# A change to a kernel

A Trainium2 kernel in raw Bass for eight cores. Each change is traced through the code before it is run; then its result is given, and at the end why.

## The inputs

From the reference program:

~~~python
D_MODEL = 2048
BATCH = 8
SEQ = 2048
DEPTH = 1
CHUNK = 64
N_META = 16
E_CONV = D_MODEL // 2
E_SSM = D_MODEL // 2
CONV_WIDTH = 31
SSM_GROUP = 16
SSM_STATE = 64
N_SSM_GROUPS = E_SSM // SSM_GROUP
NORM_EPS = 1e-6
LN_EPS = 1e-5
DT_MIN = 1e-3
DT_MAX = 1e-1
IN_SPLITS = (E_CONV, E_CONV, E_CONV, E_SSM, E_SSM, D_MODEL, D_MODEL)
IN_WIDTH = sum(IN_SPLITS)
kernel_name = "gated_conformer_s5_hybrid_block"
def setup_inputs(seed: int = 0) -> dict:
    key = jax.random.key(seed)
    ks = jax.random.split(key, 24)
    f32 = jnp.float32
    nrm = lambda k, shape, scale: jax.random.normal(k, shape, f32) * scale
    n_idx = jnp.arange(SSM_STATE, dtype=f32)
    lam_re = -0.5 + 0.01 * jax.random.normal(ks[10], (N_SSM_GROUPS, SSM_STATE), f32)
    lam_im = math.pi * n_idx[None, :] + 0.01 * jax.random.normal(ks[11], (N_SSM_GROUPS, SSM_STATE), f32)
    log_step = jax.random.uniform(ks[12], (N_SSM_GROUPS,), f32,
                                  math.log(DT_MIN), math.log(DT_MAX))
    return {
        "x": nrm(ks[0], (BATCH, SEQ, D_MODEL), 1.0),
        "meta": nrm(ks[1], (N_META, D_MODEL), 1.0),
        "norm_g": 1.0 + nrm(ks[2], (D_MODEL,), 0.01),
        "w_in": nrm(ks[3], (D_MODEL, IN_WIDTH), D_MODEL ** -0.5),
        "b_gate": nrm(ks[4], (2 * D_MODEL,), 0.01),
        "dw_w": nrm(ks[5], (CONV_WIDTH, 1, E_CONV), CONV_WIDTH ** -0.5),
        "dw_b": nrm(ks[6], (E_CONV,), 0.01),
        "ln_g": 1.0 + nrm(ks[7], (E_CONV,), 0.01),
        "ln_b": nrm(ks[8], (E_CONV,), 0.01),
        "w_conv": nrm(ks[9], (E_CONV, D_MODEL), E_CONV ** -0.5),
        "lam_re": lam_re,
        "lam_im": lam_im,
        "log_step": log_step,
        "b_re": nrm(ks[13], (N_SSM_GROUPS, SSM_STATE, SSM_GROUP), (2 * SSM_GROUP) ** -0.5),
        "b_im": nrm(ks[14], (N_SSM_GROUPS, SSM_STATE, SSM_GROUP), (2 * SSM_GROUP) ** -0.5),
        "c_re": nrm(ks[15], (N_SSM_GROUPS, SSM_GROUP, SSM_STATE), (2 * SSM_STATE) ** -0.5),
        "c_im": nrm(ks[16], (N_SSM_GROUPS, SSM_GROUP, SSM_STATE), (2 * SSM_STATE) ** -0.5),
        "d_skip": nrm(ks[17], (E_SSM,), 1.0),
        "w_glu": nrm(ks[18], (E_SSM, E_SSM), E_SSM ** -0.5),
        "b_glu": nrm(ks[19], (E_SSM,), 0.01),
        "w_ssm": nrm(ks[20], (E_SSM, D_MODEL), E_SSM ** -0.5),
        "w_out": nrm(ks[21], (D_MODEL, D_MODEL), D_MODEL ** -0.5),
        "final_g": 1.0 + nrm(ks[22], (D_MODEL,), 0.01),
    }
~~~

## The kernel

This version passes the check below. Parts that the changes do not touch are left out, as marked.

~~~python
import math
from contextlib import ExitStack
import numpy as np
import concourse.bass as bass
import concourse.mybir as mybir
from concourse.bass_utils import run_bass_kernel_spmd
F32 = mybir.dt.float32
BF16 = mybir.dt.bfloat16
I32 = mybir.dt.int32
AF = mybir.ActivationFunctionType
ALU = mybir.AluOpType
D = 2048
SEQ = 2048
NM = 16
NCORES = 8
E = 1024
NORM_EPS = 1e-6
LN_EPS = 1e-5
MAGIC = 12582912.0
PI = math.pi
TWO_PI = 2.0 * math.pi
C_V, C_G, C_ZC, C_U, C_ZS, C_GLC, C_GLS = 0, 1024, 2048, 3072, 4096, 5120, 7168
NTILE = 16
NCH = 258
BASE = 16512
TOP = 229368
# ... lines 27 to 31 left out
PRW = 312
class Src:
    def __init__(self, sem, step):
        self.sem, self.step, self.count = sem, step, 0
        self.snap = {}
def _mx(dst, more):
    for k, v in more.items():
        if dst.get(k, 0) < v:
            dst[k] = v
class Buf:
    def __init__(self, home=None, lo=0, hi=0):
        self.home, self.lo, self.hi = home, lo, hi
        self.w, self.r, self.p = {}, {}, {}
        self.on = home is None
        self.dead = False
class Sched:
    def __init__(self):
        self.eng = {}
        self.live = []
    def add_engine(self, name, sem):
        self.eng[name] = dict(src=Src(sem, 1), insts=[], known={})
    def touch(self, b):
        if b.on:
            assert not b.dead, b.home
            return
        b.on = True
        for o in self.live:
            if o.home != b.home and o.lo < b.hi and b.lo < o.hi:
                _mx(b.p, o.w)
                _mx(b.p, o.r)
                _mx(b.p, o.p)
                o.dead = True
        self.live.append(b)
    def op(self, eng, fn, r=(), w=(), a=(), signal=True, src=None, after=()):
        En = self.eng[eng]
        s = src if src is not None else En["src"]
        need = {}
        for b in r:
            self.touch(b)
            _mx(need, b.w if b.w else b.p)
        for b in w:
            self.touch(b)
            _mx(need, b.w)
            _mx(need, b.r)
            _mx(need, b.p)
        for b in a:
            self.touch(b)
            if b.r:
                _mx(b.p, b.w)
                _mx(b.p, b.r)
                b.w, b.r = {}, {}
            _mx(need, b.p)
        for ds, v in after:
            if need.get(ds, 0) < v:
                need[ds] = v
        kn = En["known"]
        waits = []
        for ds, v in sorted(need.items(), key=lambda t: -t[1]):
            if eng == "pe" and ds is En["src"]:
                continue
            if kn.get(ds, 0) >= v:
                continue
            waits.append((ds, v))
        out = []
        for ds, v in waits:
            if kn.get(ds, 0) >= v:
                continue
            out.append((ds.sem, v))
            _mx(kn, ds.snap.get(v, {}))
            kn[ds] = v
        if signal:
            s.count += s.step
            n = s.count
            s.snap[n] = dict(kn)
            if s is En["src"]:
                s.snap[n][s] = n
            sig = (s.sem, s.step)
        else:
            n = s.count + s.step
            sig = None
        En["insts"].append((out, fn, sig))
        for b in r:
            if b.r.get(s, 0) < n:
                b.r[s] = n
        for b in w:
            b.w = {s: n}
            b.p = {s: n}
            b.r = {}
        for b in a:
            if b.w.get(s, 0) < n:
                b.w[s] = n
        return (s, n)
    def wait_all(self, eng, events):
        En = self.eng[eng]
        En["insts"].append(([(s.sem, n) for s, n in events], None, None))
    def emit(self, name, e):
        for waits, fn, sig in self.eng[name]["insts"]:
            for sem, v in waits:
                e.wait_ge(sem, v)
            if fn is None:
                continue
            ins = fn(e)
            if sig is not None:
                ins.then_inc(sig[0], sig[1])
def build():
    nc = bass.Bass("TRN2", target_bir_lowering=False)
    S = Sched()
    def din(name, shape):
        return nc.dram_tensor(name, list(shape), F32, kind="ExternalInput").ap()
# ... lines 141 to 156 left out
    out = nc.dram_tensor("out", [SEQ, D], F32, kind="ExternalOutput").ap()
    scr = nc.dram_tensor("gscr", [20, 128, 2048], BF16).ap()
    wo_b = nc.dram_tensor("wob", [4, 128, 16, 512], BF16).ap()
    wm_b = nc.dram_tensor("wmb", [20, 128, 8, 128], BF16).ap()
# ... lines 161 to 163 left out
    out_t = out.rearrange("(c t) d -> t c d", t=16)
    es = ExitStack()
    with es:
        def sem(name):
            return es.enter_context(nc.semaphore(name))
        for n in ("pe", "act", "dve", "pool", "sp"):
            S.add_engine(n, sem("s_" + n))
        nsrc = [0]
        def dsrc():
            nsrc[0] += 1
            return Src(sem(f"d{nsrc[0]}"), 16)
        esz = {F32: 4, I32: 4, BF16: 2}
        nt = [0]
        class T:
            def __init__(self, name, shape, dt, off):
                nb = esz[dt]
                for s_ in shape[1:]:
                    nb *= s_
                assert off % 32 == 0 and off >= BASE and off + nb <= TOP, (name, off, nb)
                nt[0] += 1
                self.name = f"{name}_{nt[0]}"
                h = nc.alloc_sbuf_tensor_at(self.name, list(shape), dt, offset=off)
                self.ap = h[tuple(slice(None) for _ in shape)]
                self.lo, self.hi = off, off + nb
            def buf(self, lo=None, hi=None):
                return Buf(self.name, self.lo if lo is None else self.lo + lo,
                           self.hi if hi is None else self.lo + hi)
        pst = [es.enter_context(nc.psum_tensor(f"ps{i}", [128, 1024], F32)) for i in range(4)]
        ps2 = [t[:, :] for t in pst]
        ps = [ps2[j // 2][:, (j % 2) * 512:(j % 2 + 1) * 512] for j in range(8)]
        PB = [Buf() for _ in range(8)]
        def act(out_, in_, func, bias=0.0, scale=1.0, accum=None, r=(), w=(), a=()):
            if accum is None:
                return S.op("act", lambda e: e.activation(out=out_, in_=in_, func=func, bias=bias, scale=scale),
                            r, w, a)
            return S.op("act", lambda e: e.activation(out=out_, in_=in_, func=func, bias=bias, scale=scale,
                                                      accum_out=accum), r, w, a)
        def tt(out_, in0, in1, op, r=(), w=(), a=(), eng="dve"):
            return S.op(eng, lambda e: e.tensor_tensor(out=out_, in0=in0, in1=in1, op=op), r, w, a)
        def ts(out_, in0, s1, s2, op0, op1=None, r=(), w=(), a=(), eng="dve"):
            if op1 is None:
                return S.op(eng, lambda e: e.tensor_scalar(out=out_, in0=in0, scalar1=s1, scalar2=None, op0=op0),
                            r, w, a)
            return S.op(eng, lambda e: e.tensor_scalar(out=out_, in0=in0, scalar1=s1, scalar2=s2, op0=op0,
                                                       op1=op1), r, w, a)
        def stt(out_, in0, scalar, in1, op0, op1, r=(), w=(), a=()):
            return S.op("dve", lambda e: e.scalar_tensor_tensor(out=out_, in0=in0, scalar=scalar, in1=in1,
                                                                op0=op0, op1=op1), r, w, a)
        def cp(eng, out_, in_, r=(), w=(), a=()):
            if eng == "act":
                return S.op("act", lambda e: e.copy(out=out_, in_=in_), r, w, a)
            return S.op(eng, lambda e: e.tensor_copy(out=out_, in_=in_), r, w, a)
        def recip(out_, in_, r=(), w=(), a=()):
            return S.op("dve", lambda e: e.reciprocal(out=out_, in_=in_), r, w, a)
        def mm(out_, lhsT, rhs, start, stop, r=(), w=(), signal=False):
            return S.op("pe", lambda e: e.matmul(out_, lhsT, rhs, start=start, stop=stop), r, w, signal=signal)
        def tr(out_, in_, idn, r=(), w=(), signal=False):
            return S.op("pe", lambda e: e.transpose(out_, in_, idn), r, w, signal=signal)
        def dma(q, out_, in_, src, r=(), w=(), a=(), after=()):
            return S.op(q, lambda e: e.dma_start(out=out_, in_=in_), r, w, a, src=src, after=after)
        coff = [CONST0]
        def const(name, shape, dt):
            nb = esz[dt]
            for s_ in shape[1:]:
                nb *= s_
            t = T(name, shape, dt, coff[0])
            coff[0] += (nb + 31) // 32 * 32
            assert coff[0] <= XM0
            return t, t.buf()
# ... lines 233 to 250 left out
        SSQ, _ = const("ssq", [128, 18], F32)
        RST, _ = const("rst", [128, 18], F32)
        SQ4, _ = const("sq4", [128, 4], F32)
        HPI, HPIb = const("hpi", [128, 1], F32)
        LWOFF = coff[0]
        LW = T("lw", [128, 4, 8, 64], F32, LWOFF)
# ... lines 257 to 259 left out
        XM = T("xm", [128, 4, 16, 512], BF16, XM0)
        XMB = [XM.buf((j // 4) * 16384, (j // 4 + 1) * 16384) for j in range(NTILE)]
        XMM = T("xmm", [128, 16, 16], BF16, XM0 + 65536)
        XMMb = XMM.buf()
        U = T("u", [128, 64, 2, 8, 16], BF16, US0)
        UB = [U.buf(q * 2048, (q + 1) * 2048) for q in range(16)]
        YS = T("ys", [128, 8, 2048], BF16, US0)
        YSB = [[YS.buf(b * 4096 + n * 1024, b * 4096 + n * 1024 + 1024) for n in range(4)] for b in range(8)]
        PT = [T(f"pt{i}", [128, 16, 64], F32, D0 + 4096 * i) for i in range(4)]
        PTb = [t.buf() for t in PT]
        WU = [T(f"wu{i}", [128, 16, 512], BF16, D0 + 16384 + 16384 * i) for i in range(2)]
        WUB = [[t.buf(4096 * c, 4096 * c + 4096) for c in range(4)] for t in WU]
        XS = [T(f"xs{i}", [128, 2048], BF16, D0 + 49152 + 4096 * i) for i in range(2)]
        XSb = [t.buf() for t in XS]
        GF = T("gf", [128, 2048], F32, D0 + 57344)
        GFb = GF.buf()
        UM = T("um", [16, 1024], BF16, D0 + 65536)
        UMb = UM.buf()
        UT = T("ut", [128, 32, 16], F32, D0 + 65536 + 2048)
        UTb = UT.buf()
        XT = [T(f"xt{i}", [128, 2048], F32, D0 + 69632 + 8192 * i) for i in range(3)]
        XTb = [t.buf() for t in XT]
        XTs = [dsrc() for _ in range(3)]
        SMP = T("smp", [128, 16, 64], F32, D0 + 94208)
        SMPb = SMP.buf()
        WUs = [[dsrc() for _ in range(4)] for _ in range(2)]
        io = SMP.ap.rearrange("p a b -> p (a b)")[:, 0:256]
        S.op("pool", lambda e: e.iota(io[:, 0:240], [[1, 240]], base=0, channel_multiplier=-1,
                                      allow_small_or_imprecise_dtypes=True), w=(SMPb,))
        ts(IDP.ap, io[:, 0:240], 0.0, None, ALU.is_equal, r=(SMPb,), w=(IDPb,))
        seq = list(range(6)) + ["m"] + list(range(6, NTILE))
        NSEQ = len(seq)
        def load_x(i, after=()):
            if i >= NSEQ:
                return None
            t = seq[i]
            sl = i % 3
            if t == "m":
                return dma("sp", XT[sl].ap[0:16, :], meta, XTs[sl], w=(XTb[sl],))
            return dma("sp", XT[sl].ap, x_t[t], XTs[sl], w=(XTb[sl],), after=after)
        def load_wu(i, c, after=()):
            dma("pool", WU[i].ap[:, 4 * c:4 * c + 4, :], wu_d[i][:, 4 * c:4 * c + 4, :], WUs[i][c],
                w=(WUB[i][c],), after=after)
        G1R = T("g1r", [1, 2048], F32, D0)
        G1Rb = G1R.buf()
        ON1 = T("on1", [1, 128], F32, D0 + 8192)
        ON1b = ON1.buf()
        S.op("dve", lambda e: e.memset(ON1.ap, 1.0), w=(ON1b,))
        dma("sp", G1R.ap, norm_g.unsqueeze(0), dsrc(), w=(G1Rb,))
        ev_x = {0: load_x(0)}
        for c in range(4):
            load_wu(0, c)
        ev_x[1] = load_x(1)
        ev_x[2] = load_x(2, (ev_x[0],))
        dma("sp", PRM.ap, prm_d, dsrc(), w=(PRMb,))
        for n in range(4):
            mm(ps[n], ON1.ap, G1R.ap[:, n * 512:(n + 1) * 512], True, True, r=(ON1b, G1Rb), w=(PB[n],), signal=True)
        cp("act", GF.ap[:, 0:1024], ps2[0], r=(PB[0], PB[1]), a=(GFb,))
        cp("dve", GF.ap[:, 1024:2048], ps2[1], r=(PB[2], PB[3]), a=(GFb,))
        STB = [Buf() for _ in range(18)]
        def norm(i):
            t = seq[i]
            n = 16 if t == "m" else 128
            xt, xs = XT[i % 3].ap[0:n, :], XS[i % 2].ap[0:n, :]
            bx, bs = XTb[i % 3], XSb[i % 2]
            q, rr = SSQ.ap[0:n, i:i + 1], RST.ap[0:n, i:i + 1]
            act(xs, xt, AF.Square, accum=q, r=(bx,), w=(bs, STB[i]))
            act(q, q, AF.Sqrt, bias=NORM_EPS, scale=1.0 / D, r=(STB[i],), w=(STB[i],))
            recip(rr, q, r=(STB[i],), w=(STB[i],))
            stt(xs, xt, rr, GF.ap[0:n, :], ALU.mult, ALU.mult, r=(bx, GFb, STB[i]), w=(bs,))
        tb = [0]
        def trans(i):
            t = seq[i]
            xs, bs = XS[i % 2], XSb[i % 2]
            if t == "m":
                bk = tb[0] % 4
                tb[0] += 1
                pT = ps[bk].bitcast(BF16)
                for k in range(16):
                    tr(pT[:, k * 16:k * 16 + 16], xs.ap[0:16, k * 128:(k + 1) * 128], ident[0:16, 0:16],
                       r=(bs, IDPb), w=(PB[bk],), signal=(k == 15))
                cp("dve", XMM.ap, pT[:, 0:256].rearrange("p (k t) -> p k t", k=16), r=(PB[bk],), w=(XMMb,))
                return
            for h in range(2):
                bk = tb[0] % 4
                tb[0] += 1
                pT = ps[bk].bitcast(BF16)
                for k8 in range(8):
                    k = 8 * h + k8
                    tr(pT[:, k8 * 128:(k8 + 1) * 128], xs.ap[:, k * 128:(k + 1) * 128], ident,
                       r=(bs, IDPb), w=(PB[bk],), signal=(k8 == 7))
                cp("dve" if h == 0 else "act",
                   XM.ap[:, t // 4, 8 * h:8 * h + 8, (t % 4) * 128:(t % 4 + 1) * 128],
                   pT.rearrange("p (k t) -> p k t", k=8), r=(PB[bk],), a=(XMB[t],))
        def xmt(j, k):
            return XM.ap[:, j // 4, k, (j % 4) * 128:(j % 4 + 1) * 128]
        ub = [0]
        def uproj(i, nb):
            t = seq[i]
            bk = 4 + ub[0] % 4
            ub[0] += 1
            n = 16 if t == "m" else 128
            for k in range(16):
                mm(ps[bk][0:n, :], XMM.ap[:, k, :] if t == "m" else xmt(t, k), WU[nb].ap[:, k, :], k == 0, k == 15,
                   r=(XMMb if t == "m" else XMB[t], WUB[nb][k // 4]), w=(PB[bk],), signal=(k == 15))
            if t == "m":
                cp("act", UM.ap[:, nb * 512:(nb + 1) * 512], ps[bk][0:16, :], r=(PB[bk],), a=(UMb,))
                return
            act(U.ap[:, nb * 32:(nb + 1) * 32, t // 8, t % 8, :],
                ps[bk].rearrange("p (g h) -> p g h", h=16), AF.Copy,
                r=(PB[bk],), a=tuple(UB[nb * 8:nb * 8 + 8]))
        def umeta():
            for par in range(2):
                for nb in range(2):
                    bk = 4 + ub[0] % 4
                    ub[0] += 1
                    mm(ps[bk], SEL8.ap[:, par, :], UM.ap[:, nb * 512:(nb + 1) * 512], True, True,
                       r=(SEL8b, UMb), w=(PB[bk],), signal=True)
                    tt(UT.ap, ps[bk].rearrange("p (g h) -> p g h", h=16),
                       MK16.ap.unsqueeze(1).broadcast_to([128, 32, 16]), ALU.mult, r=(PB[bk], MK16b), w=(UTb,))
                    S.op("dve", lambda e, nb=nb, par=par: e.tensor_reduce(
                        out=UTR.ap[:, nb * 32:(nb + 1) * 32, par], in_=UT.ap, axis=mybir.AxisListType.X,
                        op=ALU.add), r=(UTb,), a=(UTRb,))
            cp("dve", UGM.ap, UTR.ap, r=(UTRb,), w=(UGMb,))
        UTR = T("utr", [128, 64, 2], F32, D0 + 94208 + 3584)
        UTRb = UTR.buf()
        assert D0 + 94208 + 3584 + 512 <= TOP
        def consts():
            def iota(ap, pat, base, cm, b, dt_ok=True):
                S.op("pool", lambda e: e.iota(ap, pat, base=base, channel_multiplier=cm,
                                              allow_small_or_imprecise_dtypes=True), w=(b,))
            iota(IOT.ap, [[1, NCH]], 0, 0, IOTb)
            iota(JJ.ap[:, 0:8], [[-1, 8]], 7, 0, JJb)
            iota(JJ.ap[:, 8:16], [[1, 8]], 1, 0, JJb)
            S.op("pool", lambda e: e.memset(HPI.ap, PI / 2.0), w=(HPIb,))
            v = io[:, 0:128]
            iota(v, [[1, 128]], 0, -1, SMPb)
# ... lines 397 to 416 left out
        def params():
            P = PRM.ap
            lre, lim, stp = P[:, 0:64], P[:, 64:128], P[:, 128:192]
            sm = [SMP.ap[:, i, :] for i in range(14)]
            R = (SMPb, PRMb)
            W = (SMPb,)
            are, th, t1, omf, den, nr, cr, ci, t2 = sm[4:13]
            def frac(dst, srcap):
                ts(t1, srcap, MAGIC, MAGIC, ALU.add, ALU.subtract, r=R, w=W)
                tt(dst, srcap, t1, ALU.subtract, r=R, w=W)
# ... lines 427 to 456 left out
            RT = (SMPb, PRMb, bt_, bn)
# ... lines 458 to 491 left out
        WR = [T(f"wr{i}", [128, 16, 128], BF16, D0 + 4096 * i) for i in range(4)]
        WRb = [t.buf() for t in WR]
        WRs = [dsrc() for _ in range(4)]
        GST = [T(f"gst{i}", [128, 2048], BF16, D0 + 16384 + 4096 * i) for i in range(2)]
        GSTb = [t.buf() for t in GST]
        GSTs = [dsrc() for _ in range(2)]
        YST = [T(f"yst{i}", [128, 2, 8, 128], BF16, D0 + 24576 + 4096 * i) for i in range(2)]
        YSTb = [[t.buf(0, 2048), t.buf(2048, 4096)] for t in YST]
        DD = [T(f"dd{i}", [128, 4, 2, 2, 128], BF16, D0 + 32768 + 4096 * i) for i in range(2)]
        DDb = [t.buf() for t in DD]
        PQ = [T(f"pq{i}", [128, 2, NCH], F32, D0 + 40960 + 2080 * i) for i in range(2)]
        PQb = [t.buf() for t in PQ]
        ZZ = [T(f"zz{i}", [128, NCH], F32, D0 + 45120 + 1056 * i) for i in range(2)]
        ZZb = [t.buf() for t in ZZ]
        SS = [T(f"ss{i}", [128, NCH], F32, D0 + 47232 + 1056 * i) for i in range(2)]
        SSb = [t.buf() for t in SS]
        UGo = (D0 + 90592, D0 + 49344)
        UG = [T(f"ug{i}", [128, 4, 2, 129], BF16, UGo[i]) for i in range(2)]
# ... lines 510 to 523 left out
        CS = [T(f"cs{i}", [128, 4, 2, NCH], F32, CSo[i]) for i in range(2)]
        CSb = [t.buf() for t in CS]
        BCT = [T(f"bct{i}", [128, 4, 4, 16], F32, D0 + 92704 + 1024 * i) for i in range(4)]
        BCTb = [t.buf() for t in BCT]
        BCTs = [dsrc() for _ in range(4)]
        MT = [T(f"mt{i}", [128, 4, 8, 16], F32, D0 + 67648 + 2048 * i) for i in range(4)]
        MTb = [t.buf() for t in MT]
# ... lines 531 to 535 left out
        NG = len(gate_m)
        SCRb = [Buf() for _ in range(NG)]
        scr_slot = {gm[0]: i for i, gm in enumerate(gate_m)}
        def load_gate_w(i):
            if i < NG:
                dma("pool", WR[i % 4].ap, wm_d[gate_m[i][0]], WRs[i % 4], w=(WRb[i % 4],))
        pj = [0]
        def gate_unit(i, n):
# ... lines 544 to 549 left out
            for k in range(16):
                mm(ps[bk], WR[sl].ap[:, k, :], XM.ap[:, n, k, :], k == 0, k == 15,
                   r=(WRb[sl],) + tuple(XMB[4 * n:4 * n + 4]), w=(PB[bk],), signal=(k == 15))
                if k == 7:
                    yield
# ... lines 555 to 558 left out
        def gate_halves():
            for i in range(NG):
                for n in range(4):
                    yield from gate_unit(i, n)
                    yield
        fill = gate_halves()
        def pump(n):
            for _ in range(n):
                next(fill, None)
        mb = [0]
        def misc():
            bk = 6 + mb[0] % 2
            mb[0] += 1
            return bk
        def load_bc(q):
            if q < 16:
                dma("sp", BCT[q % 4].ap, bc_d[:, 4 * q:4 * q + 4], BCTs[q % 4], w=(BCTb[q % 4],))
        def lwv(i, q):
            return LW.ap[:, i, :, 4 * q:4 * q + 4].rearrange("p t g -> p g t").unsqueeze(3).broadcast_to(
                [128, 4, 8, 16])
        def bcv(i, q):
            return BCT[q % 4].ap[:, :, i, :].unsqueeze(2).broadcast_to([128, 4, 8, 16])
        def prep_wt(q):
            s = q % 2
            tt(MT[0].ap, lwv(0, q), bcv(0, q), ALU.mult, r=(LWb, BCTb[q % 4]), w=(MTb[0],))
            tt(MT[1].ap, lwv(1, q), bcv(1, q), ALU.mult, r=(LWb, BCTb[q % 4]), w=(MTb[1],))
            tt(WT[s].ap, MT[0].ap, MT[1].ap, ALU.subtract, r=(MTb[0], MTb[1]), w=(WTb[s],))
            ts(CM[s].ap, BCT[q % 4].ap[:, :, 2, :], SGN.ap, None, ALU.mult, r=(BCTb[q % 4], SGNb), w=(CMb[s],))
        def prep_g1(q):
            s = q % 2
            tt(MT[2].ap, lwv(2, q), bcv(2, q), ALU.mult, r=(LWb, BCTb[q % 4]), w=(MTb[2],))
            tt(MT[3].ap, lwv(3, q), bcv(3, q), ALU.mult, r=(LWb, BCTb[q % 4]), w=(MTb[3],))
            tt(G1[s].ap, MT[2].ap, MT[3].ap, ALU.subtract, r=(MTb[2], MTb[3]), w=(G1b[s],))
        def prep_wv(q):
            s = q % 2
            bk = misc()
            pT = ps[bk].bitcast(BF16)
            for g in range(4):
                tr(pT[:, g * 128:(g + 1) * 128], WT[s].ap[:, g].rearrange("p t h -> p (t h)"), ident,
                   r=(WTb[s], IDPb), w=(PB[bk],), signal=(g == 3))
            p3 = pT[:, 0:512].rearrange("p (g n) -> p g n", g=4)
            act(WV[s].ap[:, :, 0:128], p3, AF.Copy, r=(PB[bk],), a=(WVb[s],))
            act(WV[s].ap[:, :, 128:192], p3[:, :, 0:64], AF.Copy, scale=-1.0, r=(PB[bk],), a=(WVb[s],))
        def prep_m7(q):
            s = q % 2
            tt(DM7[s].ap, MK7.ap.unsqueeze(1).broadcast_to([128, 4, 16]),
               PRM.ap[:, PR_D16 + 4 * q:PR_D16 + 4 * q + 4].unsqueeze(2).broadcast_to([128, 4, 16]), ALU.mult,
               r=(MK7b, PRMb), w=(DM7b[s],))
            bk = misc()
            for g in range(4):
                mm(ps[bk][:, g * 16:(g + 1) * 16], WT[s].ap[:, g].rearrange("p t h -> p (t h)"), CM[s].ap[:, g, :],
                   True, True, r=(WTb[s], CMb[s]), w=(PB[bk],), signal=(g == 3))
            tt(M7[s].ap, ps[bk][:, 0:64].rearrange("p (g h) -> p g h", g=4), DM7[s].ap, ALU.add,
               r=(PB[bk], DM7b[s]), w=(M7b[s],))
        def prep_t(q):
            s = q % 2
            bk = misc()
            for t in range(8):
                sh = 7 - t
                mm(ps[bk][:, t * 64:(t + 1) * 64], IDP.ap[:, 16 * sh:16 * sh + 128],
                   M7[s].ap.rearrange("p g h -> p (g h)"), True, True, r=(IDPb, M7b[s]), w=(PB[bk],),
                   signal=(t == 7))
            act(TT[s].ap.rearrange("p g t h -> p t g h"), ps[bk].rearrange("p (t g h) -> p t g h", t=8, g=4), AF.Copy,
                r=(PB[bk],), w=(TTb[s],))
        def prep_g2(q):
            s = q % 2
            bk = misc()
            mm(ps[bk], PERM.ap, G1[s].ap.rearrange("p g t h -> p (g t h)"), True, True, r=(PERMb, G1b[s]),
               w=(PB[bk],), signal=True)
            act(G2[s].ap.rearrange("p g t h -> p (g t h)"), ps[bk], AF.Copy, r=(PB[bk],), w=(G2b[s],))
        def tab_a(q):
            s = q % 2
            for g in range(4):
                act(CS[s].ap[:, g, 0, :], IOT.ap, AF.Copy, scale=OM8.ap[:, 4 * q + g:4 * q + g + 1],
                    r=(IOTb, OM8b), w=(CSb[s],) if g == 0 else (), a=(CSb[s],) if g else ())
        def tab_b(q):
            s = q % 2
            v0, v1 = CS[s].ap[:, :, 0, :], CS[s].ap[:, :, 1, :]
            act(v1, v0, AF.Identity, bias=MAGICT.ap, r=(CSb[s], MAGICb), w=(CSb[s],))
            stt(v1, v1, MAGIC, v0, ALU.subtract, ALU.subtract, r=(CSb[s],), w=(CSb[s],))
        def tab_c(q):
            s = q % 2
            v0, v1 = CS[s].ap[:, :, 0, :], CS[s].ap[:, :, 1, :]
            act(v0, v1, AF.Abs, r=(CSb[s],), w=(CSb[s],))
            act(v1, v1, AF.Sin, scale=-TWO_PI, r=(CSb[s],), w=(CSb[s],))
            act(v0, v0, AF.Sin, bias=HPI.ap, scale=-TWO_PI, r=(CSb[s], HPIb), w=(CSb[s],))
        MAGICT, MAGICb = const2 = (T("magic", [128, 1], F32, LWOFF + 8192), None)
        MAGICb = MAGICT.buf()
        S.op("pool", lambda e: e.memset(MAGICT.ap, MAGIC), w=(MAGICb,))
        def ugt(q):
            s = q % 2
            bk = misc()
            pT = ps[bk].bitcast(BF16)
            for i in range(8):
                tr(pT[:, i * 128:(i + 1) * 128],
                   U.ap[:, 4 * q + i // 2, i % 2].rearrange("p t h -> p (t h)"), ident,
                   r=(UB[q], IDPb), w=(PB[bk],), signal=(i == 7))
            uv = UG[s].ap.rearrange("p g r c -> p (g r) c")
            cp("dve", uv[:, :, 1:129], pT.rearrange("p (i c) -> p i c", i=8), r=(PB[bk],), a=(UGb[s],))
            cp("dve", uv[:, :, 0:1], UGM.ap[:, 4 * q:4 * q + 4, :].rearrange("p g r -> p (g r)").unsqueeze(2),
               r=(UGMb,), a=(UGb[s],))
        def vmm(g):
            s, gi, v = (g // 4) % 2, g % 4, g % 2
            rhs = UG[s].ap[:, gi].rearrange("p r c -> p (r c)")
            mm(ps2[v][:, 0:NCH], WV[s].ap[:, gi, 0:128], rhs, True, True, r=(WVb[s], UGb[s]), w=(PB[2 * v],),
               signal=False)
            mm(ps2[v][:, 512:512 + NCH], WV[s].ap[:, gi, 64:192], rhs, True, True, r=(WVb[s], UGb[s]),
               w=(PB[2 * v + 1],), signal=True)
        def chain(g):
            s, gi, v = (g // 4) % 2, g % 4, g % 2
            pv = ps2[v].rearrange("p (v n) -> p v n", v=2)[:, :, 0:NCH].rearrange("p v (r c) -> p v c r", r=2)
            tt(PQ[v].ap.rearrange("p v (c r) -> p v c r", r=2), pv,
               CS[s].ap[:, gi].rearrange("p v (c r) -> p v c r", r=2), ALU.mult,
               r=(PB[2 * v], PB[2 * v + 1], CSb[s]), w=(PQb[v],))
            tt(ZZ[v].ap, PQ[v].ap[:, 0, :], PQ[v].ap[:, 1, :], ALU.add, r=(PQb[v],), w=(ZZb[v],))
            S.op("dve", lambda e: e.tensor_tensor_scan(
                out=SS[v].ap, data0=R8.ap[:, g:g + 1].broadcast_to([128, NCH]), data1=ZZ[v].ap, initial=0.0,
                op0=ALU.mult, op1=ALU.add), r=(R8b, ZZb[v]), w=(SSb[v],))
# ... lines 677 to 695 left out
        def btr(b, par):
            ys = b % 2
            bk = misc()
            pT = ps[bk].bitcast(BF16)
            for t in range(8):
                tr(pT[:, t * 128:(t + 1) * 128], YST[ys].ap[:, par, t, :], ident, r=(YSTb[ys][par], IDPb),
                   w=(PB[bk],), signal=(t == 7))
            cp("dve" if par == 0 else "act", YS.ap[:, b, par * 1024:(par + 1) * 1024], pT, r=(PB[bk],),
               w=(YSB[b][2 * par], YSB[b][2 * par + 1]))
        consts()
        par = params()
        norm(0)
        ev_x[3] = load_x(3)
        load_wu(1, 0, (ev_x[3],))
        norm(1)
        ev_x[4] = load_x(4)
        order = ["T0", "N2", "T1", "N3"]
        b_after = {8: 1, 9: 1, 10: 2, 11: 2, 12: 2, 13: 2, 14: 1, 15: 2}
        nbu = 0
        for i in range(NSEQ):
            order += [f"A{i}"]
            for _ in range(b_after.get(i, 0)):
                order += [f"B{nbu}"]
                nbu += 1
            if i + 2 < NSEQ:
                order += [f"T{i + 2}"]
            if i + 4 < NSEQ:
                order += [f"N{i + 4}"]
        order += [f"B{i}" for i in range(nbu, NSEQ)]
        for o in order:
            i = int(o[1:])
            if o[0] == "N":
                norm(i)
                ev_x[i + 3] = load_x(i + 3)
                if i + 3 in (5, 7, 9):
                    load_wu(1, (i + 3 - 3) // 2, (ev_x[i + 3],))
            elif o[0] == "T":
                trans(i)
            elif o[0] == "A":
                uproj(i, 0)
                if i >= 7:
                    next(par, None)
                    next(par, None)
                if i == 12:
                    for q in range(4):
                        load_bc(q)
                if i == NSEQ - 2:
                    prep_wt(0)
                    tab_a(0)
                if i == NSEQ - 1:
                    tab_b(0)
                    prep_wv(0)
            else:
                uproj(i, 1)
                if i == 7:
                    umeta()
                if i == nbu:
                    for i_ in range(4):
                        load_gate_w(i_)
# ... lines 755 to 764 left out
        WB = [T("wb0", [128, 16, 512], BF16, D0 + 82272), T("wb1", [128, 16, 512], BF16, D0 + 32768),
              T("wb2", [128, 16, 512], BF16, D0 + 49152), T("wb3", [128, 16, 512], BF16, D0 + 82272)]
        WBb = [t.buf() for t in WB]
        WBs = [dsrc() for _ in range(3)]
        wb_src = [wg_d[0], wg_d[1], wv_d[0], wv_d[1]]
        def load_wb(i):
            dma("pool", WB[i].ap, wb_src[i], WBs[i % 3], w=(WBb[i],))
# ... lines 772 to 824 left out
        A = T("a", [128, 128, 16, 8], BF16, D0)
        AB = [A.buf(b * 4096, (b + 1) * 4096) for b in range(8)]
        AT = [[A.buf(nb * 16384, (nb + 1) * 16384) for _ in range(NTILE)] for nb in range(2)]
        WGL = T("wgl", [128, 8, 1024], BF16, D0 + 65536)
        WGLb = WGL.buf()
        dma("pool", WGL.ap, wglu_d, dsrc(), w=(WGLb,))
        bank8 = [0]
        def nb8():
            bank8[0] += 1
            return bank8[0] % 8
        def tok_unit(wt, wb_, j, bk):
            for k in range(16):
                mm(ps[bk], xmt(j, k), wt.ap[:, k, :], k == 0, k == 15, r=(XMB[j], wb_), w=(PB[bk],),
                   signal=(k == 15))
        def av(nb, j):
            return A.ap[:, nb * 64:(nb + 1) * 64, j, :]
        VM = T("vm", [16, 2, 1024], BF16, LWOFF)
        VMb = VM.buf()
        def meta_unit(which, wt, wb_, nb, bk):
            for k in range(16):
                mm(ps[bk][0:16, :], XMM.ap[:, k, :], wt.ap[:, k, :], k == 0, k == 15, r=(XMMb, wb_), w=(PB[bk],),
                   signal=(k == 15))
            dst = VM.ap[:, which, nb * 512:(nb + 1) * 512]
            if which == 0:
                act(dst, ps[bk][0:16, :], AF.Tanh, scale=0.5, r=(PB[bk],), a=(VMb,))
            else:
                stt(dst, VM.ap[:, 0, nb * 512:(nb + 1) * 512], 1.0, ps[bk][0:16, :], ALU.add, ALU.mult,
                    r=(PB[bk], VMb), w=(VMb,))
        casts = [("w", 0, i) for i in range(10)] + [("o", n, h) for n in range(4) for h in range(2)]
        casts += [("w", 1, i) for i in range(10)]
        def cast(ev):
            if not casts:
                return
            k_, p_, q_ = casts.pop(0)
            if k_ == "o":
                dma("pool", wo_b[p_][:, 8 * q_:8 * q_ + 8, :], wo_d[p_][:, 8 * q_:8 * q_ + 8, :], dsrc(),
                    w=(WODb[p_][q_],), after=(ev,))
            else:
                dma("pool", wm_b[10 * p_ + q_], (wcv_d if p_ else wss_d)[6 + q_], dsrc(), w=(WMDb[10 * p_ + q_],),
                    after=(ev,))
        for nb in range(2):
            meta_unit(0, WB[nb], WBb[nb], nb, nb8())
            for j in range(NTILE):
                bk = nb8()
                tok_unit(WB[nb], WBb[nb], j, bk)
                if nb == 1 and j >= 3 and j % 2 == 1:
                    cast((S.eng["pe"]["src"], S.eng["pe"]["src"].count))
                act(av(nb, j), ps[bk].rearrange("p (g h) -> p g h", h=8), AF.Tanh, scale=0.5, r=(PB[bk],),
                    w=(AT[nb][j],))
            if nb == 0:
                load_wb(3)
        def v_unit(nb, j, bk):
            tok_unit(WB[2 + nb], WBb[2 + nb], j, bk)
            if j % 2 == 1:
                cast((S.eng["pe"]["src"], S.eng["pe"]["src"].count))
            stt(av(nb, j), av(nb, j), 1.0, ps[bk].rearrange("p (g h) -> p g h", h=8), ALU.add, ALU.mult,
                r=(PB[bk],), w=(AT[nb][j],), a=tuple(AB[4 * nb:4 * nb + 4]))
        WTC = [T(f"wtc{i}", [128, 16, 48], BF16, LWOFF + 5120 + 1536 * i) for i in range(2)]
        WTCb = [t.buf() for t in WTC]
        WTCs = [dsrc() for _ in range(2)]
        WC = [T(f"wc{i}", [128, 16, 3, 128], BF16, D0 + 32768 + 12288 * i) for i in range(2)]
        WCb = [[t.buf(6144 * h, 6144 * h + 6144) for h in range(2)] for t in WC]
        AG = [T(f"ag{i}", [128, 8, 130], BF16, D0 + 57344 + 2080 * i) for i in range(2)]
        AGb = [t.buf() for t in AG]
        CO = T("co", [128, 8, 16, 128], BF16, D0)
        COb = [CO.buf(b * 4096, (b + 1) * 4096) for b in range(8)]
        CNb = [CO.buf(b * 4096, (b + 1) * 4096) for b in range(8)]
        GG = T("gg", [128, 8, 512], BF16, D0 + 81920)
        GGb = [GG.buf(m * 1024, m * 1024 + 1024) for m in range(8)]
        TMP = [T(f"tmp{i}", [128, 512], BF16, D0 + 81920 + 1024 * i) for i in range(4)]
        TMPb = [t.buf() for t in TMP]
        AMT = T("amt", [128, 64, 8], F32, D0 + 61504)
        AMTb = AMT.buf()
        AMR = T("amr", [128, 128], F32, D0 + 63552)
        AMRb = AMR.buf()
        DWB = T("dwb", [128, 1024], F32, LWOFF)
        DWBb = DWB.buf()
        LST = T("lst", [128, 16, 2, 6], F32, LWOFF + 4096)
        LSTb = LST.buf()
        LMV = T("lmv", [128, 16, 2], F32, LWOFF + 4864)
        LMVb = LMV.buf()
        LRS = T("lrs", [128, 2, 16], F32, LWOFF + 4992)
        LRSb = LRS.buf()
        def load_wtc(b):
            if b < 8:
                dma("pool", WTC[b % 2].ap, wtc_d[:, 16 * b:16 * b + 16, :], WTCs[b % 2], w=(WTCb[b % 2],))
        def build_wc(b, h):
            if b >= 8:
                return
            s = b % 2
            wv_ = WTC[s].ap[:, 8 * h:8 * h + 8, :]
            tt(WC[s].ap[:, 8 * h:8 * h + 8].rearrange("p g o (t h) -> p g (o t) h", h=8),
               wv_.unsqueeze(3).broadcast_to([128, 8, 48, 8]),
               MK8H.ap.unsqueeze(1).unsqueeze(1).broadcast_to([128, 8, 48, 8]), ALU.mult,
               r=(WTCb[s], MK8Hb), w=(WCb[s][h],))
            if h == 1:
                load_wtc(b + 2)
        def ameta():
            for nb in range(2):
                bk = 2 * nb
                mm(ps[bk], SEL16.ap, VM.ap[:, 1, nb * 512:(nb + 1) * 512], True, True, r=(SEL16b, VMb),
                   w=(PB[bk],), signal=True)
                tt(AMT.ap, ps[bk].rearrange("p (g h) -> p g h", h=8),
                   MK8.ap.unsqueeze(1).broadcast_to([128, 64, 8]), ALU.mult, r=(PB[bk], MK8b), w=(AMTb,))
                S.op("dve", lambda e, nb=nb: e.tensor_reduce(
                    out=AMR.ap[:, nb * 64:(nb + 1) * 64], in_=AMT.ap, axis=mybir.AxisListType.X, op=ALU.add),
                    r=(AMTb,), a=(AMRb,))
            cp("dve", AGM.ap, AMR.ap, r=(AMRb,), w=(AGMb,))
        cb = [0]
        def cbank():
            cb[0] += 1
            return cb[0] % 4
        fb = [0]
        def fbank():
            fb[0] += 1
            return 4 + fb[0] % 4
        def conv_tr(b, h):
            sl = h % 2
            bk = cbank()
            pT = ps[bk].bitcast(BF16)
            for i in range(8):
                tr(pT[:, i * 128:(i + 1) * 128], A.ap[:, 16 * b + 8 * h + i].rearrange("p t h -> p (t h)"), ident,
                   r=(AB[b], IDPb), w=(PB[bk],), signal=(i == 7))
            cp("act", AG[sl].ap[:, :, 2:130], pT.rearrange("p (g c) -> p g c", g=8), r=(PB[bk],), a=(AGb[sl],))
            cp("act", AG[sl].ap[:, :, 1:2], AGM.ap[:, 16 * b + 8 * h:16 * b + 8 * h + 8].unsqueeze(2), r=(AGMb,),
               a=(AGb[sl],))
# ... lines 951 to 965 left out
        def stats(t, h):
            S.op("dve", lambda e: e.bn_stats(out=LST.ap[:, t, h, :], in_=CO.ap[:, 4 * h:4 * h + 4, t, :]),
                 r=tuple(COb[4 * h:4 * h + 4]), a=(LSTb,))
        def glu_unit(n, m):
            bk = fbank()
            for k in range(8):
                mm(ps[bk], WGL.ap[:, k, m * 128:(m + 1) * 128], YS.ap[:, k, n * 512:(n + 1) * 512], k == 0, k == 7,
                   r=(WGLb, YSB[k][n]), w=(PB[bk],), signal=(k == 7))
            act(GG.ap[:, m, :], ps[bk], AF.Tanh, bias=BLH.ap[:, m:m + 1], scale=0.5, r=(PB[bk], BLHb), w=(GGb[m],))
        def glu_fin(n, m):
            y = YS.ap[:, m, n * 512:(n + 1) * 512]
            stt(y, GG.ap[:, m, :], 1.0, y, ALU.add, ALU.mult, r=(GGb[m],), w=(YSB[m][n],))
        ZRo = [90112, 94208, 65536, 69632, 73728, 77824]
        ZR = [T(f"zr{i}", [128, 16, 128], BF16, D0 + o) for i, o in enumerate(ZRo)]
        ZRb = [t.buf() for t in ZR]
        ZRs = [dsrc() for _ in ZRo]
        zslot = [0, 1, 2, 3, 4, 5, 0, 1] + [2, 3, 4, 5, 0, 1, 0, 1]
        def load_z(i):
            if i < 16:
                s = zslot[i]
                dma("pool", ZR[s].ap, wm_d[i], ZRs[s], w=(ZRb[s],))
        tmpn = [0]
        def z_unit(i, n, dst, dstB):
            bk = fbank()
            s = zslot[i]
            for k in range(16):
                mm(ps[bk], ZR[s].ap[:, k, :], XM.ap[:, n, k, :], k == 0, k == 15,
                   r=(ZRb[s],) + tuple(XMB[4 * n:4 * n + 4]), w=(PB[bk],), signal=(k == 15))
            tp = tmpn[0] % 4
            tmpn[0] += 1
            act(TMP[tp].ap, ps[bk], AF.Silu, r=(PB[bk],), w=(TMPb[tp],))
            m = i % 8
            y = dst.ap[:, m, n * 512:(n + 1) * 512]
            tt(y, y, TMP[tp].ap, ALU.mult, r=(TMPb[tp],), w=(dstB[m][n],))
# ... lines 1000 to 1007 left out
        for i in range(2):
            S.op("pool", lambda e, i=i: e.memset(AG[i].ap[:, :, 0:1], 0.0), w=(AGb[i],))
        def fill_glu():
            for n in range(4):
                for m in range(8):
                    yield glu_unit(n, m)
                for m in range(8):
                    glu_fin(n, m)
        def fill_zs():
            for i in range(2, 6):
                load_z(i)
            for i in range(8):
                for n in range(4):
                    yield z_unit(i, n, YS, YSB)
                if i + 6 < 12:
                    load_z(i + 6)
                for _ in range(2):
                    cast((S.eng["pe"]["src"], S.eng["pe"]["src"].count))
        def fill_v1():
            for j in range(NTILE):
                yield v_unit(1, j, fbank())
        def fill_3b():
            yield from fill_v1()
            load_z(0)
            load_z(1)
            yield from fill_glu()
            yield from fill_zs()
        gen = fill_3b()
        def fillg(n):
            for _ in range(n):
                next(gen, None)
        fillg(1)
        ameta()
        dma("sp", DWB.ap, dw_b.partition_broadcast(128), dsrc(), w=(DWBb,))
        build_wc(1, 0)
        build_wc(1, 1)
        conv_tr(0, 0)
        def conv_block(b, n1, n2, n3, n4):
            conv_tr(b, 1)
            fillg(n1)
            conv_mm(b, 0)
            build_wc(b + 2, 0)
            fillg(n2)
            if b < 7:
                conv_tr(b + 1, 0)
            fillg(n3)
            conv_mm(b, 1)
            build_wc(b + 2, 1)
            fillg(n4)
        for b in range(4):
            if b < 3:
                conv_block(b, 1, 1, 1, 1)
            else:
                conv_block(b, 2, 2, 2, 2)
        for b in range(4, 6):
# ... lines 1063 to 1072 left out
        for t in range(16):
            S.op("dve", lambda e, t=t: e.bn_aggr(out=LMV.ap[:, t, :], in_=LST.ap[:, t]), r=(LSTb,), a=(LMVb,))
        rs_, nm_ = LRS.ap[:, 0, :], LRS.ap[:, 1, :]
        fillg(3)
# ... lines 1077 to 1079 left out
        for t in range(16):
            ts(CO.ap[:, :, t, :], CO.ap[:, :, t, :], rs_[:, t:t + 1], nm_[:, t:t + 1], ALU.mult, ALU.add,
               r=tuple(COb) + (LRSb,), a=tuple(CNb))
        fillg(5)
        YC = T("yc", [128, 8, 2048], BF16, D0)
        YCB = [[YC.buf(b * 4096 + n * 1024, b * 4096 + n * 1024 + 1024) for n in range(4)] for b in range(8)]
        def yc_tr(b, h):
            bk = cbank()
            pT = ps[bk].bitcast(BF16)
            for t in range(8):
                tr(pT[:, t * 128:(t + 1) * 128], CO.ap[:, b, 8 * h + t, :], ident, r=(CNb[b], IDPb), w=(PB[bk],),
                   signal=(t == 7))
            return pT, bk
# ... lines 1093 to 1099 left out
        for _ in gen:
            pass
        GR = [T(f"gr{i}", [128, 2048], BF16, D0 + 57344 + 4096 * i) for i in range(4)]
        GRb = [t.buf() for t in GR]
        GRs = [dsrc() for _ in range(4)]
        GRh = [dsrc() for _ in range(4)]
        MW = [T(f"mw{i}", [128, 8, 128], BF16, D0 + 73728 + 2048 * i) for i in range(4)]
        MWb = [t.buf() for t in MW]
        MWs = [dsrc() for _ in range(4)]
        MA = [T(f"ma{i}", [128, 512], F32, D0 + 86016 + 2048 * i) for i in range(4)]
        MAb = [t.buf() for t in MA]
# ... lines 1111 to 1115 left out
        def load_gw(wm_i):
            s = grn[0] % 4
            grn[0] += 1
            dma("pool", GR[s].ap.rearrange("p (k n) -> p k n", k=16), wm_d[wm_i], GRs[s], w=(GRb[s],))
            return s
        def load_gr(wm_i):
            s = grn[0] % 4
            grn[0] += 1
            i = scr_slot[wm_i]
            dma("sp", GR[s].ap, scr[i], GRh[s], r=(SCRb[i],), w=(GRb[s],))
            return s
        def load_mw(src):
            s = mwn[0] % 4
            mwn[0] += 1
            dma("pool", MW[s].ap, src, MWs[s], w=(MWb[s],))
            return s
        def zc_phase():
            for i in range(8, 16):
                for n in range(4):
                    z_unit(i, n, YC, YCB)
                if i < 10:
                    load_z(i + 4)
                elif 12 <= i < 14:
                    load_z(i + 2)
                if i >= 11 and len(w4) < 2:
                    j = len(w4)
                    w4.append([load_gw(16 + j), load_gw(32 + j), load_mw(wcv_d[j]), load_mw(wss_d[j])])
        w4 = []
        zc_phase()
        while len(w4) < 2:
            j = len(w4)
            w4.append([load_gw(16 + j), load_gw(32 + j), load_mw(wcv_d[j]), load_mw(wss_d[j])])
        def pmm(w_, wb_, src, srcB, n, bk):
            for k in range(8):
                mm(ps[bk], w_.ap[:, k, :], src.ap[:, k, n * 512:(n + 1) * 512], k == 0, k == 7,
                   r=(wb_, srcB[k][n]), w=(PB[bk],), signal=(k == 7))
        for j in range(6):
            sc_, ss_, wc_, ws_ = w4[j]
            for n in range(4):
                tn = (j * 4 + n) % 2
                for which, sl in ((0, sc_), (1, ss_)):
                    bk = nb8()
                    gw = GR[sl].ap.rearrange("p (k n) -> p k n", k=16)
                    for k in range(16):
                        mm(ps[bk], gw[:, k, :], XM.ap[:, n, k, :], k == 0, k == 15,
                           r=(GRb[sl],) + tuple(XMB[4 * n:4 * n + 4]), w=(PB[bk],), signal=(k == 15))
                    bc_ = 16 * which + j
# ... lines 1163 to 1173 left out
        WO = [T("wo0", [128, 16, 512], BF16, XM0 + 40960), T("wo1", [128, 16, 512], BF16, US0),
# ... lines 1175 to 1177 left out
        def load_wo(n, h):
            dma("sp", WO[n].ap[:, 8 * h:8 * h + 8, :], wo_b[n][:, 8 * h:8 * h + 8, :], WOs[n][h],
                r=(WODb[n][h],), w=(WOb[n][h],))
        MV = [T(f"mv{i}", [128, 8, 128], BF16, D0 + 73728 + 2048 * i) for i in range(4)]
# ... lines 1182 to 1185 left out
        def prefetch(i):
            if i < len(work):
                kind, j = work[i]
                s = i % 4
                pend.append((load_gr(32 + j if kind == "s" else 16 + j), s))
                d = j - 6 if kind == "s" else j + 4
                dma("sp", MV[s].ap, wm_b[d], MVs[s], r=(WMDb[d],), w=(MVb[s],))
# ... lines 1193 to 1217 left out
        FG = T("fg", [128, 2048], F32, LWOFF)
# ... lines 1219 to 1226 left out
        JK = T("jk", [128, 2048], BF16, D0 + 94208)
        JKb = JK.buf()
        STF = [Buf() for _ in range(16)]
        final = []
        def load_x5(t):
            if t < NTILE:
                dma("sp", X5[t % 3].ap, x_t[t], X5s[t % 3], w=(X5b[t % 3],))
        for t in range(3):
            load_x5(t)
        def mt(k, t):
            if k < 6:
                return M0.ap[:, k, t * 128:(t + 1) * 128], M0B[k][t // 4]
            return M1.ap[:, k - 6, t * 128:(t + 1) * 128], M1B[k - 6][t // 4]
# ... lines 1240 to 1255 left out
        def o_unit(t, n):
            bk = nb8()
            for k in range(16):
                l_, lb = mt(k, t)
                mm(ps[bk], l_, WO[n].ap[:, k, :], k == 0, k == 15, r=(lb, WOb[n][k // 8]), w=(PB[bk],),
                   signal=(k == 15))
            sl = slice(n * 512, (n + 1) * 512)
            stt(H5[t % 3].ap[:, sl], ps[bk], 0.5, X5[t % 3].ap[:, sl], ALU.mult, ALU.add,
                r=(PB[bk], X5b[t % 3]), w=(H5b[t % 3][n],))
        def o_fin(t):
            s = t % 3
            h = H5[s].ap
            q, rr = SSQ.ap[:, t:t + 1], RST.ap[:, t:t + 1]
            act(JK.ap, h, AF.Square, accum=q, r=tuple(H5b[s]), w=(JKb, STF[t]))
            act(q, q, AF.Sqrt, bias=NORM_EPS, scale=1.0 / D, r=(STF[t],), w=(STF[t],))
            recip(rr, q, r=(STF[t],), w=(STF[t],))
            stt(h, h, rr, FG.ap, ALU.mult, ALU.mult, r=(STF[t], FGb), w=tuple(H5b[s]))
            final.append(dma("sp", out_t[t], h, H5s[s], r=tuple(H5b[s])))
            load_x5(t + 3)
# ... lines 1275 to 1289 left out
                def _(e):
                    S.emit("sp", e)
                @block.tensor
                def _(e):
                    S.emit("pe", e)
                @block.scalar
                def _(e):
                    S.emit("act", e)
                @block.vector
                def _(e):
                    S.emit("dve", e)
                @block.gpsimd
                def _(e):
                    S.emit("pool", e)
    return nc
def layouts(p):
    w_in = p["w_in"]
    def blocks(w, c0, nblk, n):
        k = w.shape[0] // 128
        return np.ascontiguousarray(
            w[:, c0:c0 + nblk * n].reshape(k, 128, nblk, n).transpose(2, 1, 0, 3))
# ... lines 1311 to 1326 left out
    prm[:, PR_D16:PR_D16 + 64] = np.tile(p["d_skip"].reshape(64, 16).T, (8, 1))
# ... lines 1328 to 1345 left out
_PARAMS = ["meta", "norm_g", "w_in", "b_gate", "dw_w", "dw_b", "ln_g", "ln_b", "w_conv", "lam_re", "lam_im",
           "log_step", "b_re", "b_im", "c_re", "c_im", "d_skip", "w_glu", "b_glu", "w_ssm", "w_out", "final_g"]
def kernel(**inputs):
    xs = np.ascontiguousarray(np.asarray(inputs["x"], dtype=np.float32))
    params = layouts({k: np.ascontiguousarray(np.asarray(inputs[k], dtype=np.float32)) for k in _PARAMS})
    nc = build()
    in_maps = []
    for c in range(NCORES):
        m = dict(params)
        m["x"] = xs[c]
        in_maps.append(m)
    res = run_bass_kernel_spmd(nc, in_maps, core_ids=list(range(NCORES)))
    return np.stack([np.asarray(r["out"], dtype=np.float32) for r in res.results], axis=0)
~~~

## The check

Each version is built for the chip and then run in the instruction-level simulator with its race detector on. The run must end, and the outputs must be finite and agree with the reference within bounds. A version can fail by a data race, a semaphore race, a deadlock, NaN or inf, wrong values, a read of memory that it has not written, or a refusal by the build. The simulator fills memory that was never written with NaN and refuses most reads of bytes that still belong to an earlier tile.

## Change 1, to the kernel above

~~~diff
--- before.py
+++ after.py
@@ -188,8 +188,8 @@
             def buf(self, lo=None, hi=None):
                 return Buf(self.name, self.lo if lo is None else self.lo + lo,
                            self.hi if hi is None else self.lo + hi)
-        pst = [es.enter_context(nc.psum_tensor(f"ps{i}", [128, 1024], F32)) for i in range(4)]
-        ps2 = [t[:, :] for t in pst]
+        pst = [es.enter_context(nc.psum_tensor(f"ps{i}", [128, 2048], F32)) for i in range(2)]
+        ps2 = [t[:, h * 1024:(h + 1) * 1024] for t in pst for h in range(2)]
         ps = [ps2[j // 2][:, (j % 2) * 512:(j % 2 + 1) * 512] for j in range(8)]
         PB = [Buf() for _ in range(8)]
         def act(out_, in_, func, bias=0.0, scale=1.0, accum=None, r=(), w=(), a=()):
@@ -317,13 +317,17 @@
         cp("act", GF.ap[:, 0:1024], ps2[0], r=(PB[0], PB[1]), a=(GFb,))
         cp("dve", GF.ap[:, 1024:2048], ps2[1], r=(PB[2], PB[3]), a=(GFb,))
         STB = [Buf() for _ in range(18)]
+        DT0 = 7
         def norm(i):
             t = seq[i]
             n = 16 if t == "m" else 128
             xt, xs = XT[i % 3].ap[0:n, :], XS[i % 2].ap[0:n, :]
             bx, bs = XTb[i % 3], XSb[i % 2]
             q, rr = SSQ.ap[0:n, i:i + 1], RST.ap[0:n, i:i + 1]
-            act(xs, xt, AF.Square, accum=q, r=(bx,), w=(bs, STB[i]))
+            if i >= DT0:
+                act(pst[0][:, :], xt, AF.Square, accum=q, r=(bx,), w=tuple(PB[0:4]) + (STB[i],))
+            else:
+                act(xs, xt, AF.Square, accum=q, r=(bx,), w=(bs, STB[i]))
             act(q, q, AF.Sqrt, bias=NORM_EPS, scale=1.0 / D, r=(STB[i],), w=(STB[i],))
             recip(rr, q, r=(STB[i],), w=(STB[i],))
             stt(xs, xt, rr, GF.ap[0:n, :], ALU.mult, ALU.mult, r=(bx, GFb, STB[i]), w=(bs,))
@@ -351,6 +355,12 @@
                 cp("dve" if h == 0 else "act",
                    XM.ap[:, t // 4, 8 * h:8 * h + 8, (t % 4) * 128:(t % 4 + 1) * 128],
                    pT.rearrange("p (k t) -> p k t", k=8), r=(PB[bk],), a=(XMB[t],))
+        XTR = dsrc()
+        def trans_dma(i):
+            t = seq[i]
+            S.op("act", lambda e: e.dma_start_transpose(
+                out=XM.ap[:, t // 4, :, (t % 4) * 128:(t % 4 + 1) * 128], in_=XS[i % 2].ap),
+                 (XSb[i % 2],), (XMB[t],), src=XTR)
         def xmt(j, k):
             return XM.ap[:, j // 4, k, (j % 4) * 128:(j % 4 + 1) * 128]
         ub = [0]
@@ -717,8 +727,10 @@
             for _ in range(b_after.get(i, 0)):
                 order += [f"B{nbu}"]
                 nbu += 1
-            if i + 2 < NSEQ:
+            if i + 2 < DT0:
                 order += [f"T{i + 2}"]
+            if DT0 <= i + 3 < NSEQ:
+                order += [f"T{i + 3}"]
             if i + 4 < NSEQ:
                 order += [f"N{i + 4}"]
         order += [f"B{i}" for i in range(nbu, NSEQ)]
@@ -730,7 +742,10 @@
                 if i + 3 in (5, 7, 9):
                     load_wu(1, (i + 3 - 3) // 2, (ev_x[i + 3],))
             elif o[0] == "T":
-                trans(i)
+                if i >= DT0:
+                    trans_dma(i)
+                else:
+                    trans(i)
             elif o[0] == "A":
                 uproj(i, 0)
                 if i >= 7:
~~~

### Trace

1. The diff, hunk by hunk.
 - PSUM: four `[128, 1024]` tensors become two `[128, 2048]` F32 tensors; `ps2` and `ps` are slices of them.
 - `norm`: for `i >= DT0` (7) the Square writes its elementwise result to `pst[0]`, banks 0 to 3, guarded by `PB[0:4]`, instead of to XS.
 - `trans_dma`: a DMA transpose on the ACT queue from `XS[i % 2]` into XM, signalling one new source, `XTR = dsrc()`.
 - The order list: T below 7 keeps distance 2; T from 7 on gets distance 3.
 - Dispatch: T with `i >= DT0` calls `trans_dma`.

2. PSUM space. Each tensor holds 2048 * 4 = 8192 bytes per partition, four banks; two tensors give 16384 bytes, all eight banks. `ps2` enumerates pst[0] halves, then pst[1] halves, so `ps[j]` covers columns 512*(j%4) of pst[j//4], exactly one 2 KiB bank for each j. The matmul outputs still stay in one bank each. The numbering of PB is unchanged, so this hunk closes.

3. The indices. `seq` is 0..5, "m", 6..15, so NSEQ = 17, index 6 is the meta tile, and index 7 is tile 6. Index 16 is tile 15. No index from 7 on is "m", so `n` is 128 and `xt` matches `pst[0][:, :]` in shape, 128 by 2048. The free size 2048 is below the 4K PSUM limit the Trainium skill gives for ScalarE, and the write is fp32. The accumulator goes to SSQ in SBUF as before.

4. Could the Square collide in PSUM? It writes `tuple(PB[0:4])`, so it waits on every earlier writer and reader of banks 0 to 3. N7 is emitted after T5 and before T6. T6's PE transposes write one of those banks and wait for N7's Square through `PB[bk].w`. N8 follows T6 and waits for its DVE copy to XMM through `PB[bk].r`. `uproj` and `umeta` use `bk = 4 + ub[0] % 4`, and `prep_wv` uses 6 or 7. The banks that `params` might use are left out. Every printed access to banks 0 to 3 is ordered.

5. The order by hand. Prologue: T0 N2 T1 N3.
 - i=0: A0 T2 N4. i=1: A1 T3 N5. i=2: A2 T4 N6. i=3: A3 T5 N7.
 - i=4: A4 T6 T7 N8. i=5: A5 T8 N9. i=6: A6 T9 N10.
 - i=13: A13 T16, no N17. Every index 0 to 16 is transposed once, before its A.
 - The norms before the loop are 0 and 1; N2 to N16 follow. Nothing is missing or doubled.

6. Does the transpose write the right bytes? Both sides are BF16 and 128 * 2048 elements. The destination `[128, 16, 128]` receives, per k, the transpose of columns k*128 to k*128+127, as `trans` does. It is issued from ACT, which is HWDGE, goes to SBUF, has 2-byte elements, 128 partitions, and columns that start at multiples of 256 bytes within XM. All DMA transposes here are on one stream, ACT, so the two-stream corruption rule does not apply. The exact operand rules of the builder for the 3-D output are not given by the Trainium skill; no printed constraint is broken.

7. Data dependences of `trans_dma`. It reads `XSb[i % 2]`, so it waits for the DVE `stt` of norm(i), and writes `XMB[t]`, which `uproj` reads with a wait on XTR. T7 signals XTR to 16, T8 to 32, T9 to 48, up to T16 at 160. The lambda closes over the function's own `i` and `t`, so there is no late binding. `UTR`, UM and XMM are untouched.

8. Who protects the XS slot from reuse? N9's `stt` writes XS[1], which T7 reads. `XSb[1].r` holds {XTR: 16}, so DVE waits for XTR >= 16. In the old form the reader was PE, with completion in order. Now it is a DMA, and T8 has been emitted before N9 with the same source. Question: can T8 be in flight while T7 has not finished?

9. What holds T8 back? T8 on ACT waits for `XSb[0].w`, the DVE tick of N8's `stt`. That `stt` writes XS[0], whose last reader is T6 on PE, not a DMA. It also reads XT[2], GF and STB[8], none of them on XTR. N8's Square waits for its x load and for banks 0 to 3. A5's ACT copy waits for PE on a bank from 4 to 7, and A5 reads tile 5, which was transposed by PE. `XMB[7]` is in the same home as the rest of XM, so `touch` adds nothing from XMB[6]. The first reader of T7's output is A7, emitted later. So no instruction before T8 waits for XTR >= 16, and the ACT queue only issues the DMA.

10. Does same-queue issue order close it? The Trainium skill's DMA page says completion is not FIFO per issuing engine: a DMA runs on up to 16 SDMA engines, each posting its own +1, and two DMAs in flight on one semaphore can let a wait pass before the first has landed. With T7 at 15 of 16 increments and T8 having posted one, the semaphore reads 16 while T7 still reads XS[1] or writes XM. DVE's wait for 16 is met by increments from either DMA.

11. Does it recur? At i=6, T9 waits for N9's `stt`, which needed XTR >= 16, but nothing there waits for 32. T9 is then issued with T8 possibly in flight, and N10's wait for 32 can be met by T9's increments. The pattern holds to the end, because each T(i+3) is emitted before N(i+4), whose wait is on the previous transpose. PE's wait for 16 at A7 has the same defect, since T8 is already emitted and nothing holds it behind T7's count. The last, T16 at 160, is the total of all increments and is sound.

12. Comparison with the other DMA sources: `XTs` has one source per slot, and the wait that frees the slot precedes the next load on that source. `GSTs`, `WRs`, `BCTs` and `MWs` are likewise per slot. XTR is the only printed one shared by two slots with both in flight.

13. Deadlock? T7 on ACT waits for N7's DVE `stt`, which stands behind operations emitted earlier, N7's Square and Sqrt on ACT among them. T8 waits for N8, emitted before it. Every wait points to an earlier emitted operation, so no cycle arises.

14. Weighing. The PSUM merge, the Square into banks 0 to 3, the order and the shapes hold. The fault is structural and on every schedule: the wait for XTR >= 16 is made while T7's and T8's increments are unordered. The resulting data races on XS[1] and XM follow only from that ambiguous wait, so the semaphore race is expected to be reported first. A smaller risk is a builder rule on the transpose operands.

Verdict before the run: it fails with a semaphore race (chance of passing: 13 in 100).

### Result

The version failed with a semaphore race.

~~~text
SemaphoreRace: Activation (I-10156) increments semaphore 118:d14 from 16 to 32 and is not ordered after PE (I-722)'s wait for it >= 16, which can be met by Activation (I-10147) (incremented it to 16) and also by this update: on hardware the wait may pass after either.
~~~

## Trying a fix

Step 11 names this wait: PE (I-722) is A7's wait for tile 6. Activation (I-10147) is T7, raising d14, which is XTR, to 16; Activation (I-10156) is T8, raising it to 32. Each XS slot needs its own source, as step 12's comparison shows.

~~~diff
--- before.py
+++ after.py
@@ -356,10 +356,10 @@
                    XM.ap[:, t // 4, 8 * h:8 * h + 8, (t % 4) * 128:(t % 4 + 1) * 128],
                    pT.rearrange("p (k t) -> p k t", k=8), r=(PB[bk],), a=(XMB[t],))
-        XTR = dsrc()
+        XTR = [dsrc() for _ in range(2)]
         def trans_dma(i):
             t = seq[i]
             S.op("act", lambda e: e.dma_start_transpose(
                 out=XM.ap[:, t // 4, :, (t % 4) * 128:(t % 4 + 1) * 128], in_=XS[i % 2].ap),
-                 (XSb[i % 2],), (XMB[t],), src=XTR)
+                 (XSb[i % 2],), (XMB[t],), src=XTR[i % 2])
         def xmt(j, k):
             return XM.ap[:, j // 4, k, (j % 4) * 128:(j % 4 + 1) * 128]
~~~

T9 waits for N9's `stt`, which itself waits for T7's full count on the odd source. T9's increment is therefore ordered after those that A7 counts, and each slot repeats this. The totals become 80 and 80, with one semaphore more. Remaining risks are the semaphore supply and whether the transpose into the 3-D, strided XM slice gives the right values, which the race report hid. Both look modest. Chance of passing: 85 in 100.

The patched version passed the check.

The pass confirms the forecast: the patch cures the fault in the simulator, and the patched version was not run on a chip. It adds no wait between the transposes. N9's `stt` already had to wait for T7 before it rewrote its XS slot; now only T7 can meet that count. T7 and T8 may still be in flight together, so the change keeps its overlap and gives up one semaphore.

## Why change 1 failed

The deciding rule is settled from the checker's source: an increment that a wait did not count is safe when it is ordered after that wait or after the increments counted. T8 had neither order. Before the change, PE made these transposes and signalled its own semaphore in order.

A chip is exposed too. By the Trainium skill's DMA page, two DMAs in flight can fill each other's count, so A7 could read tile 6 early (not run).

The trace in hindsight. The forecast was right. Steps 8 to 11 decided it: step 9 shows that nothing before T8 waits for XTR >= 16, and step 11 names the PE wait that was reported. The DVE wait at N9, put first in step 10, has the same defect but is not the one reported. Recounted: ten transposes, T7 to T16, end at 160; N10 waits for 32 with T9 possibly in flight.

Step 6's column alignment rests partly on `XM0`, whose value is left out. Step 4 leaves the banks of `params` open. The patched version's pass settles for the checker the transpose operands, the Square into `pst[0]` and the PSUM merge. The trace named no separate second fault.

To carry over. When PE transposes become DMA transposes on one semaphore, list which are issued before the first wait for 16. For each reuse of a semaphore, find the instruction that orders the later DMA after each wait on the earlier count, or after the increments which that wait counts, on PE as well as DVE.
